# A change to a kernel

A Trainium2 kernel in raw Bass. Each change is traced through the code before it is run; then its result is given, and at the end why.

## The inputs

From the reference program:

~~~python
D_MODEL = 1024
BATCH = 1
SEQ = 512
DEPTH = 2
N_A_LAYERS = DEPTH // 2
N_B_LAYERS = DEPTH - N_A_LAYERS
LRU_WIDTH = D_MODEL * 3 // 2
LRU_BLOCKS = 16
LRU_BLOCK_W = LRU_WIDTH // LRU_BLOCKS
CONV_WIDTH = 4
LRU_C = 8.0
N_Q_HEADS = 16
N_KV_HEADS = 2
GROUP = N_Q_HEADS // N_KV_HEADS
HEAD_DIM = 64
ATT_WIDTH = N_Q_HEADS * HEAD_DIM
WINDOW = 128
BLOCK = 128
EPS = 1e-6
DEPTH_2 = 1
H_NSA = 4
H_DIL = 6
H_SB = 6
DIL_PAIRS = ((128, 1), (512, 4), (2048, 16))
N_DIL_GROUPS = len(DIL_PAIRS)
H_PER_DIL = H_DIL // N_DIL_GROUPS
CMP_LEN = 32
CMP_STRIDE = 16
CMP_HIDDEN = 128
SEL_BLOCK = 64
SEL_TOPK = 16
WIN_NSA = 512
Q_BLOCK = 128
D_FF = 4 * D_MODEL
N_SOFTMAX_HEADS = H_NSA + H_DIL
RMS_EPS = 1e-6
NEG_INF = -1e30
FORCE_BONUS = 1e4
NSA_Q_W = H_NSA * HEAD_DIM
NSA_KV_W = 6 * HEAD_DIM
NSA_GATE_W = 3 * H_NSA
DIL_W = 3 * H_DIL * HEAD_DIM
SB_W = 3 * H_SB * HEAD_DIM
D_PROJ = NSA_Q_W + NSA_KV_W + NSA_GATE_W + DIL_W + SB_W
D_CAT = (H_NSA + H_PER_DIL + H_SB) * HEAD_DIM
def setup_inputs(seed=0):
    out = dict(first_inputs(seed))
    for name, value in second_inputs(seed + 1).items():
        if name != "x":
            out[name + "_2"] = value
    return out
def setup_inputs(seed=0):
    import zlib
    import numpy as np
    out = dict(_drawn_inputs(seed))
    spreads = {}
    factors = {'a_norm_g': 4.885,
     'a_gate_r_b': 8.0,
     'a_gate_i_b': 8.0,
     'kv_norm_g': 8.0,
     'k_norm_g': 8.0,
     'b_norm_g': 8.0,
     'q_norm_g': 8.0,
     'sinks': 27.627,
     'norm_mix_2': 18.774,
     'norm_mlp_2': 27.88,
     'qk_gain_nsa_2': 40.587,
     'qk_gain_dil_2': 53.004,
     'cmp_pe_2': 24.816}
    for name, (base, spread) in spreads.items():
        noise = np.random.default_rng([zlib.crc32(name.encode()), seed]).standard_normal(out[name].shape)
        drawn = base * np.exp(spread * noise) if base else spread * noise
        out[name] = jnp.asarray(drawn.astype(out[name].dtype))
    for name, factor in factors.items():
        out[name] = (out[name] * factor).astype(out[name].dtype)
    return out
~~~

## The kernel

This version passes the check below. Parts that the changes do not touch are left out, as marked.

~~~python
from contextlib import ExitStack
import numpy as np
import concourse.bass as bass
from concourse import mybir
F32 = mybir.dt.float32
F32R = mybir.dt.float32r
ALU = mybir.AluOpType
ACT = mybir.ActivationFunctionType
AX = mybir.AxisListType
P = 128
D = 1024
S = 512
# ... lines 13 to 20 left out
UNIT = 1024
RING = 4
# ... lines 23 to 42 left out
U_G2 = U_G1 + 4
U_G3 = U_G2 + 4
U_OUT2 = U_G3 + 4
U_MLP = U_OUT2 + 8
MLP_CHUNKS = 4
UNITS = U_MLP + 16 * MLP_CHUNKS
U_POOL = U_GB
# ... lines 50 to 55 left out
def source_unit(u):
# ... lines 57 to 65 left out
    for first, count, at in ((U_G1, 4, 4), (U_F0, 1, 8), (U_G2, 4, 9), (U_F1, 1, 17), (U_F4, 1, 18), (U_G4, 4, 19), (U_F2, 2, 23),
                             (U_G3, 4, 25), (U_F3, 2, 29)):
# ... lines 68 to 82 left out
                  ("q", 1), ("k", 1), ("nsa", 4), ("dil", 2), ("sinks", 16), ("pe", 32), ("w2", 2 * HD)]:
    PC[_name] = _at
    _at += _n
NPAR = _at
A_P = 0
A_QRAW, A_SQH = 0, 2048
A_VS, A_KT, A_SG = 4096, 8192, 9728
A_OT, A_BIAS, A_TAB = 14208, 15232, 16512
A_SWA = A_BIAS + 768
A_HID, A_KCR, A_KCD = A_BIAS + 1024, A_BIAS + 1088, A_BIAS + 1152
A_RG = A_OT
A_END = A_TAB + 2048
A_PT1, A_PT2 = 1024, 5504
A_R0, A_R1, A_R2, A_SQG, A_CT, A_RAW = 0, 2048, 3584, 5120, 6656, 7168
A_CT1 = 5120
A_LT = 7552
A_ST = A_BIAS + 512
A_QRAW1 = A_SG + 2048
A_TANH = 2560
A_YT = (3584, A_BIAS + 256)
A_VD, A_VST, A_VN = 8576, 10112, 11648
A_OT2, A_VC4, A_HIDT, A_BIAS4, A_BIASD = 12160, 14208, 14464, 14720, 14720
T_D0, T_D1, T_D2, T_DC, T_STK, T_CMP = 0, 256, 768, 1280, 1792, 1920
NTAB = 2048
ITEMS1 = {-3: ("gate", 4, 8), 14: ("gate", 5, 6), 30: ("gate", 6, 6), 46: ("gate", 7, 6)}
TURNS2 = dict(zip((28, 30, 31, 33, 34, 36, 37, 39, 40, 42, 43, 45),
                  [("q", 0), ("q", 2), ("q", 4), ("k", 0), ("k", 2), ("k", 4), ("q", 1), ("q", 3), ("q", 5), ("k", 1), ("k", 5), ("k", 3)]))
LATE = "nnDnDnnDnDnnDnDnnDnDnnnn"
PIECE_STEPS = {"G1": (0, 1, 2, 3, 4, 5, 6, 7), "G2": (9, 12, 13, 14, 15, 16, 17, 18), "G3": (20, 23, 24, 25, 26, 27, 28, 29)}
PIECES = {step: (name, q // 2, q % 2) for name, steps in PIECE_STEPS.items() for q, step in enumerate(steps)}
# ... lines 113 to 118 stand in the diff
TAILS = {1: {-1: ((0, 0, 6),), 0: ((1, 0, 6), (0, 6, 7), (1, 6, 7)), 1: ((2, 0, 4),), TURN_LAG - 1: ((2, 4, 7), (3, 0, 4))},
         2: {-1: ((0, 0, 4),), 0: ((1, 0, 4),), 1: ((2, 0, 1),), TURN_LAG - 1: ((2, 1, 5), (0, 4, 5), (1, 4, 5))}}
BEGUN = {a: {m: max(end for parts in steps.values() for n, _, end in parts if n == m)
             for m in {n for parts in steps.values() for n, _, _ in parts}} for a, steps in TAILS.items()}
EVAC = {"gate": "D"}
SCORE_BANKS = {1: (0, 1, 2), 2: (0, 1, 2, 7)}
F_UNIT = {0: U_F0, 1: U_F1, 4: U_F4, 2: U_F2, 5: U_F5, 3: U_F3, 6: U_F6}
F_ORDER = (1, 4, 2, 5, 3, 6)
MIX_TILE = {0: 10, 1: 7, 2: 8, 3: 6, 4: 9, 5: 0}
MIX_ORDER = (3, 4, 0, 5, 2, 1)
Q_TILE, KS_TILE, KW_TILE = 2, 4, 5
SLOT2 = {"stick": 0, "nsa": 2, "dil": 2}
def plan():
    seg1 = [("wout", m, "X") for m in range(8)] + [("kv", t, "A") for t in range(4)] + [("ssq", 1, "N")]
    seg1 += [("gate", 0, "D"), ("gate", 1, "D"), ("rstd", 1, "B")] + [("q0", t, "A") for t in range(4)]
    seg1 += [("kT", j, "D") for j in range(2)] + [("q1", t, "A") for t in range(4)]
    seg1 += [("qT", j, "D") for j in range(4)] + [("gate", j, "D") for j in (2, 3)]
    seg1 += [("qT", j, "D") for j in range(4, 8)]
    seg2 = [("bout", m, "X") for m in range(8)] + [("G0", t, "A") for t in range(4)] + [("ssq", 2, "N")]
    seg2 += [("F", 0, "D"), ("rstd", 2, "B"), ("F", 1, "D")] + [("G4", t, "A") for t in range(4)]
    seg2 += [("hid", 0, "A"), ("hid", 1, "A"), ("F", 4, "D")] + [("nT", j, "D") for j in range(6)]
    seg2 += [("hT", 0, "A"), ("F", 2, "D"), ("kc", 0, "A"), ("F", 5, "D"), ("F", 3, "D"), ("kcT", 0, "A"), ("F", 6, "D")]
    pieces = [(name, t) for name in PIECE_STEPS for t in range(TB)]
    seg2 += [(name, t, "A") for name, t in pieces]
    at2 = {key: 7 for key in [("F", 6)] + pieces}
    bank, free, before = {}, {}, {}
    count = {"A": 0, "D": 0}
    for seg, items in ((seg1, ITEMS1), (seg2, {})):
        for i, (name, j, who) in enumerate(seg):
            key = (name, j)
# ... lines 149 to 152 left out
            elif who == "X":
# ... lines 154 to 156 left out
            earlier = [k for k in (item[:2] for item in seg[:i]) if bank[k] == bank[key]]
            before[key] = free[earlier[-1]] if earlier else None
        for key in (item[:2] for item in items.values()):
# ... lines 160 to 162 left out
    last = {bank[item[:2]]: free[item[:2]] for item in seg2}
    return bank, free, before, last
def attention_one():
    batches = [dict(kind="swa", head=h, pair=h // 2, half=h % 2, last=h % 2 == 1) for h in range(16)]
    groups = [dict(b=h, n=n, w=[128 if n == 0 else 256]) for h in range(16) for n in range(TB)]
    return batches, groups
def attention_two():
    def stick(p):
        return [dict(kind="stick", head=2 * p + h, pair=3 + p, half=h, last=h == 1) for h in range(2)]
    def nsa(p):
        return [dict(kind=kind, head=2 * p + h, x=x, pair=p, half=h, last=h == 1 and x == 2)
                for h in range(2) for x, kind in ((1, "sel"), (2, "win"))]
    cmp_ = [dict(kind="cmp", first=n, pair=None, half=0, last=False) for n in (0, 2)]
    dil = [dict(kind="dil", head=h, pair=2, half=h, last=h == 1) for h in range(2)]
# ... lines 177 to 212 left out
        for key in (extra or {}).get(i, ()):
# ... lines 214 to 216 left out
        for key in extra[i]:
# ... lines 218 to 220 left out
def two_block_kernel(nc, x_d, weights_d, params_d, tables_d, swa_d, ident_d, out_d):
    BANK, FREE, BEFORE, LAST_USE = plan()
    ctx = ExitStack()
    with ctx:
# ... lines 225 to 229 left out
        raw = sb("raw", [P, RING, UNIT])
        wh = sb("wh", [P, RING, UNIT], F32R)
        wl = sb("wl", [P, RING, UNIT], F32R)
# ... lines 233 to 244 left out
        hold = sb("hold", [P, 2])
# ... lines 246 to 285 left out
        held = sem("unit_held")
        high_done = sem("high_done")
        split_done = sem("split_done")
        units_done = sem("units_done")
# ... lines 290 to 346 left out
        done[("wout", 7)] = (units_done, U_KV)
        for t in range(4):
            done[("kv", t)] = (units_done, U_GA)
            done[("q0", t)] = (units_done, U_Q1)
            done[("q1", t)] = (units_done, U_GB)
            done[("G0", t)] = (units_done, U_F0)
            done[("G4", t)] = (units_done, U_G4 + 4)
            for n, (name, u) in enumerate((("G1", U_G1), ("G2", U_G2), ("G3", U_G3))):
                done[(name, t)] = (piece_done, 3 * n + t + 1) if t < TB - 1 else (units_done, u + 4)
        for j in range(8):
            u = U_GA + j if j < 2 else U_GB + j - 2
            done[("gate", j)] = (units_done, u + 1)
            done[("bout", j)] = (units_done, U_BOUT + j + 1)
            done[("out2", j)] = (units_done, U_OUT2 + j + 1)
        for j in range(7):
            done[("F", j)] = (units_done, F_UNIT[j] + 1)
        done[("hid", 0)] = done[("hid", 1)] = (units_done, U_F2)
        for key in ([("ssq", 1), ("rstd", 1), ("kT", 0), ("kT", 1)] + [("qT", j) for j in range(8)]
                    + [("ssq", 2), ("rstd", 2)] + [("nT", j) for j in range(6)] + [("hT", 0), ("kc", 0), ("kcT", 0)]
                    + [("ssq", 3), ("rstd", 3)]):
# ... lines 367 to 373 left out
        def _(sp_):
            def load(j, ahead, u):
                if ahead is not None:
                    sp_.wait_ge(split_done, ahead)
                sp_.dma_start(raw[:, j, :], weights_d[u].rearrange("a p n -> (a p) n")).then_inc(loaded[j], 16)
# ... lines 379 to 391 left out
            moved = (U_G0 // RING * RING, -(-U_OUT2 // RING) * RING)
# ... lines 393 to 438 left out
        def make_attention(a):
# ... lines 440 to 475 left out
            pairs = sorted(end_of[b] for b, batch in enumerate(batches) if batch["last"])
# ... lines 477 to 573 left out
            def pe_part(pe, item, tail, behind_scores=None):
                def scores(i):
# ... lines 576 to 584 left out
                    for k, w in enumerate(g["w"]):
# ... lines 586 to 588 left out
                        elif a == 2:
# ... lines 590 to 616 left out
                def values(i):
# ... lines 618 to 620 left out
                    if i == start_of[b]:
                        if ahead_in_bank(b) is not None:
                            pe.wait_ge(*fin_of(ahead_in_bank(b)))
                        elif a == 2:
# ... lines 625 to 637 left out
                def pair_turn(p):
                    for b, batch in enumerate(batches):
                        if batch["pair"] == pair_of[p] and (batch["last"] or batch["kind"] == "dil"):
# ... lines 641 to 655 left out
                for i in range(-LOOK - 1, ng + OUT_LAG):
# ... lines 657 to 674 left out
                    if i in part_at:
# ... lines 676 to 678 left out
                        item(key, range(KD * q // parts, KD * (q + 1) // parts))
                    if a == 2 and i in PIECES:
                        item(*PIECES[i])
                    for m, k0, k1 in TAILS[a].get(i - ng, ()):
                        if k0 > 0:
                            pass
                        elif m < 3:
# ... lines 686 to 689 left out
            def act_part(act, item, behind_scores=None):
# ... lines 691 to 740 left out
                    pr = probs_of(i)[:, 0:g["w"][0]]
                    act.activation(pr, pr, ACT.Exp).then_inc(s["sprobs"], 1)
                def copy_out(i):
                    for c, blocks in groups[i]["chunks"]:
                        if c % 2 == 1 or a == 1:
                            pt_copy(act, c, blocks, lambda o, i_: act.activation(o, i_, ACT.Copy))
                for i in range(-LOOK, ng + OUT_LAG):
                    if 0 <= i + LOOK < ng:
                        soft1(i + LOOK)
                    if a == 2 and i in TAKEN:
                        item(TAKEN[i])
                    if a == 2 and i == F6_HIGH:
                        act.wait_ge(s["scores"], groups[7]["strip0"] + 1)
                        item(("F", "high"))
                    if a == 2 and i == SCALES_AT:
                        item(("scales", 0))
                    if a == 2 and i - 1 in TURNS2:
                        name, m = TURNS2[i - 1]
                        act.wait_ge(*chunk_ready(chunk_of[name, m]))
                        src = B[3 + chunk_of[name, m] % 2][:]
                        scale = hsc[:, 2:3] if name == "q" else par[:, PC["dil"] + 1:PC["dil"] + 2]
                        if DIL_ORDER.index(TURNS2[i - 1]) == 0:
                            act.wait_ge(units_done, U_G3 + 4)
                        act.activation(dil_tile(name, m, 0), src, ACT.Copy, scale=scale)
                        act.activation(doubles[DIL_ORDER.index(TURNS2[i - 1]) % 2].rearrange("p t q -> p (t q)"), src, ACT.Copy,
                                       scale=scale).then_inc(chunk_taken(chunk_of[name, m])[0], 1)
                    if 0 <= i + LOOK - 1 < ng:
                        masked(i + LOOK - 1)
                    if i == -1 and a == 2:
                        behind_scores()
                    if 0 <= i < ng:
# ... lines 772 to 777 stand in the diff
                        if p >= 2:
                            act.wait_ge(s["pair_done"], p - 1)
                        act.activation(th[:, p % 2, :], sg[:, p, :], ACT.Tanh).then_inc(tanh_done, 1)
            last_of_chunk = {c: i for i, g in enumerate(groups) for c, _ in g["chunks"]}
            def pt_copy(eng, c, blocks, copy):
                eng.wait_ge(s["pt_ready"], c + 1)
                earlier = [k for k in range(c - slots, -1, -slots) if k in last_of_chunk]
                if earlier:
                    eng.wait_ge(s["o_done"], last_of_chunk[earlier[0]] + 1)
                n = len(blocks) * P
                copy(pt[:, c % slots, 0:n], B[3 + c % 2][:, 0:n]).then_inc(s[("pt_even", "pt_odd")[c % 2]], 1)
            def dve_part(dve, link, item):
                def bias_part(kind, k):
                    if kind == "dil":
                        return (ar(A_TAB + T_STK, 256), ar(A_R1, 512), ar(A_VC4, 512))[k]
                    return bias[:, 0:256 if kind == "swa" else 512]
                def make_bias(b):
                    kind = b["kind"]
                    if kind == "cmp":
                        for h in range(4):
                            last = dve.tensor_scalar(bias4[:, :, h, :], ar(A_TAB + T_CMP, TB, 32), -slope10(6 + h), None, ALU.mult)
                        link(last)
                        return
                    h = b["head"]
                    if kind == "swa":
                        parts = [(A_SWA - A_TAB, 256, float(np.exp2(np.float32(-8.0 * (h + 1) / 16))))]
                    elif kind in ("sel", "win"):
                        parts = [(T_DC, 512, slope10(6 + h))]
                    else:
                        parts = [(T_D0, 256, slope10(h)), (T_D1, 512, slope10(2 + h)), (T_D2, 512, slope10(4 + h))]
                    for k, (t, w, slope) in enumerate(parts):
                        last = dve.tensor_scalar(bias_part(kind, k), ar(A_TAB + t, w), -slope, None, ALU.mult)
                    link(last)
                def mask1(i):
# ... lines 812 to 823 left out
                    if kind == "cmp":
                        st = g["strip0"]
                        dve.wait_ge(s["scores"], st + 1)
                        for h in range(4):
                            e = dve.tensor_tensor_reduce(pr[:, 32 * h:32 * h + 32], score_bank(st)[:, 32 * h:32 * h + 32],
                                                         bias4[:, n, h, :], -1.0, 1e29, ALU.add, ALU.min, negc[:, n, h:h + 1])
# ... lines 830 to 832 left out
                    for k, w in enumerate(g["w"]):
# ... lines 834 to 843 left out
                        elif kind == "swa":
# ... lines 845 to 847 left out
                        dve.tensor_tensor_reduce(pr[:, 0:w], z, bb, -1.0, init, ALU.add, ALU.min, out_m)\
                           .then_inc(strip_read(st)[0], 1)
                        dve.wait_ge(*strip_read(st))
                def mask2(i):
# ... lines 852 to 859 left out
                    link(dve.tensor_tensor_scan(lt[:, ::-1], pr[:, ::-1], lt[:, ::-1], 0.0, ALU.add, ALU.add))
                    dve.tensor_tensor(pr, z, lt, ALU.subtract).then_inc(strip_read(g["strip0"])[0], 1)
# ... lines 862 to 865 left out
                def divisors(bi):
# ... lines 867 to 878 left out
                    if kind == "dil":
                        link(dve.tensor_reduce(den[:], rsum[:, ring_of[bi], :, :], AX.X, ALU.add))
# ... lines 881 to 884 left out
                def finish(bi):
# ... lines 886 to 908 left out
                    if kind == "swa":
                        dve.wait_ge(s["esum"], bi + 1)
                        dve.wait_ge(s["o_done"], ended)
                        link(dve.tensor_tensor(den[:].unsqueeze(2), ov[:, :, HD:HD + 1], esink[:, bi % 2, :].unsqueeze(2),
                                               ALU.add))
# ... lines 914 to 919 left out
                    if kind in ("sel", "win"):
                        for n in range(TB):
                            e = dve.scalar_tensor_tensor(out=dst[:, n, :], in0=o[:, n, :], scalar=den[:, n:n + 1], in1=dst[:, n, :],
                                                         op0=ALU.mult, op1=ALU.add)
# ... lines 924 to 927 left out
                def pair_out(p):
                    dve.wait_ge(*pair_turned(p))
                    to = batches[groups[pairs[p]]["b"]]["pair"]
                    if a == 1:
# ... lines 932 to 935 left out
                        link(dve.scalar_tensor_tensor(out=yt, in0=th[:, p % 2, :], scalar=1.0, in1=sg[:, p, :],
                                                      op0=ALU.add, op1=ALU.mult))
                        dve.tensor_tensor(yt, B[7][:], yt, ALU.mult).then_inc(s["pair_done"], 1)
                    else:
# ... lines 940 to 943 left out
                        dve.tensor_tensor(yl[:, to, :], src, yh[:, to, :], ALU.subtract).then_inc(chunk_taken(c)[0], 1)
                for i in range(-LOOK, ng + OUT_LAG):
# ... lines 946 to 951 left out
                    if a == 2 and i in (-1, F6_LOW):
                        item(("F", "scale" if i < 0 else "low"))
# ... lines 954 to 959 left out
                    if a == 2 and i in TAKEN:
                        item(TAKEN[i])
                    if a == 1 and 0 <= i - FIN_LAG < ng and i - FIN_LAG == end_of[groups[i - FIN_LAG]["b"]]:
                        finish(groups[i - FIN_LAG]["b"])
                    if a == 1 and i in evac_at:
                        item(evac_at[i])
                    if a == 1 and i - OUT_LAG in pairs:
                        pair_out(pairs.index(i - OUT_LAG))
            def pool_part(pool):
                def dilated_scales():
# ... lines 970 to 977 left out
                    pool.tensor_scalar(v, v, 1.0 / HD, EPS, ALU.mult, ALU.add).then_inc(scale_ask, 1)
# ... lines 979 to 983 left out
                    pool.tensor_scalar(y, y, -0.5, 1.5, ALU.mult, ALU.add).then_inc(scale_step, 1)
# ... lines 985 to 1003 left out
                                       raw_[:, :, m * HD:(m + 1) * HD].unsqueeze(2).to_broadcast([P, TB, 2, HD]),
                                       rq.unsqueeze(3).to_broadcast([P, TB, 2, HD]), ALU.mult).then_inc(dil_doubled, 1)
                def split_dil(k):
                    name, m = DIL_ORDER[k]
                    src = doubles[k % 2].rearrange("p t q -> p (t q)")
                    pool.wait_ge(*chunk_taken(chunk_of[name, m]))
                    pool.wait_ge(dil_doubled, min(k + 2, len(DIL_ORDER)))
                    rows = slice(HD, P) if name == "q" else slice(0, P)
                    pool.tensor_tensor(dil_tile(name, m, name == "k")[rows, :], src[rows, :], dil_tile(name, m, 0)[rows, :],
                                       ALU.subtract).then_inc(dil_split, 1)
                for k in range(len(DIL_ORDER) + 1):
                    if k < len(DIL_ORDER):
                        double(k)
                    if k > 0:
                        split_dil(k - 1)
            return pe_part, act_part, dve_part, len(pairs), lambda p: chunk_taken(chunk_of["pair", p]), pool_part
        def slope10(i):
            return float(np.exp2(np.float32(-8.0) * np.float32(i + 1) / np.float32(10)))
        nsink = sb("nsink", [P, 16])
        ATT1, ATT2 = make_attention(1), make_attention(2)
        @block.gpsimd
        def _(pool):
            pool.memset(hold[:], 0.0).then_inc(held, 1)
            pool.wait_ge(held, 1)
            def split(u, j, lap, first):
                pool.wait_ge(loaded[j], 16 * lap + 16)
                if not first:
                    pool.wait_ge(units_done, u - RING + 1)
                pool.tensor_tensor(hold[:], hold[:], hold[:], ALU.add).then_inc(held, 1)
                pool.tensor_scalar(wh[:, j, :], raw[:, j, :], 1.0, 1.0, ALU.mult, ALU.mult).then_inc(high_done, 1)
                pool.wait_ge(high_done, u + 1)
# ... lines 1035 to 1040 stand in the diff
                    split(u, u % RING, u // RING, u < RING)
                    u += 1
                if (end - u) // RING > 0:
                    with pool.Fori(u // RING, end // RING) as lap:
                        for j in range(RING):
                            split(RING * lap + j, j, lap, False)
                for u in range(max(u, end // RING * RING), end):
                    split(u, u % RING, u // RING, False)
            def split_pair(p):
                yt = ar(A_YT[p % 2], 512)
                pool.wait_ge(att[1]["pair_done"], p + 1)
                pool.tensor_scalar(yh[:, p, :], yt, 1.0, 1.0, ALU.mult, ALU.mult).then_inc(pair_high, 1)
                pool.wait_ge(pair_high, p + 1)
                pool.tensor_tensor(yl[:, p, :], yt, yh[:, p, :], ALU.subtract).then_inc(y_ready, 1)
            assert U_GB + 6 == U_BOUT and len(ITEMS1) == 4
            done_pairs = 0
            last = U_POOL
            pool.wait_ge(split_done, U_POOL)
            for n, step in enumerate(sorted(ITEMS1)):
                while 8 * done_pairs + 7 + TURN_LAG < step:
                    split_pair(done_pairs)
                    done_pairs += 1
                split_units(last, U_BOUT + n + 1)
# ... lines 1064 to 1070 stand in the diff
        def _(pe):
            def three(out, lh, ll, rh, rl, start, stop):
                pe.matmul(out, lh, rh, start=start, stop=False)
                pe.matmul(out, lh, rl, start=False, stop=False)
                return pe.matmul(out, ll, rh, start=False, stop=stop)
            def tile(w, j, k):
                return w[:, j, k * P:(k + 1) * P]
            def feature_major(u, j, out, ah, al, n=KD, ready=None, ks=None, rows=None):
                pe.wait_ge(split_done, u + 1)
                for k in ks or range(n):
                    if ready:
                        pe.wait_ge(ready[0], ready[1] + ready[2] * k)
                    r, y = rows[k] if rows else (k, k)
                    mm = three(out, tile(wh, j, r), tile(wl, j, r), ah[:, y, :], al[:, y, :], k == 0, k == n - 1)
                if k == n - 1:
                    mm.then_inc(units_done, 1)
            def free(key):
                if BEFORE[key]:
                    who, value = BEFORE[key]
                    pe.wait_ge(FREESEM[who], value)
            def token_major(u0, units, width, name, ah, al, ready=None, only=None):
                per = KD // units
                for u in only or range(u0, u0 + units):
                    pe.wait_ge(split_done, u + 1)
                    for kk in range(per):
                        k = (u - u0) * per + kk
                        if ready:
                            pe.wait_ge(ready[0], ready[1] + ready[2] * k)
                        cols = slice(kk * (UNIT // per), kk * (UNIT // per) + width)
                        for t in range(TB):
# ... lines 1101 to 1103 left out
                            mm = three(B[BANK[(name, t)]][:, 0:width], ah[:, k, ts], al[:, k, ts],
                                       wh[:, u % RING, cols], wl[:, u % RING, cols], k == 0, k == KD - 1)
                    mm.then_inc(units_done, 1)
# ... lines 1107 to 1142 left out
            def gate_products(g):
                for r in range(2):
                    u = ri_unit(g, r)
                    pe.wait_ge(split_done, u + 1)
                    for n, (ki, o) in enumerate(GATE_TILES):
# ... lines 1148 to 1153 left out
                        mm = three(B[t % 8][:], tile(wh, u % RING, n), tile(wl, u % RING, n), yh[:, XC[g] + ki, :],
                                   yl[:, XC[g] + ki, :], first, n == 6 or GATE_TILES[n + 1][1] != o)
                    mm.then_inc(units_done, 1)
# ... lines 1157 to 1172 left out
            for k in range(9):
                u = U_WOUT + k
                pe.wait_ge(split_done, u + 1)
                pe.wait_ge(y_ready, k // 3 + 1)
                for m in range(KD):
                    if k == 0 and m >= 2:
                        pe.wait_ge(sig_done, 6 * NG - 6 + m - 1)
                    mm = three(B[m][:], tile(wh, u % RING, m), tile(wl, u % RING, m), yh[:, k, :], yl[:, k, :], k == 0, False)
                mm.then_inc(units_done, 1)
            pe.wait_ge(split_done, U_WOUT + 12)
            pe.wait_ge(y_ready, NG)
            for m in range(KD):
                for k in range(9, 12):
                    u = U_WOUT + k
                    mm = three(B[m][:], tile(wh, u % RING, m), tile(wl, u % RING, m), yh[:, k, :], yl[:, k, :], False, k == 11)
                    if m == KD - 1:
                        mm.then_inc(units_done, 1)
# ... lines 1190 to 1223 left out
            def output_tile(a, m, ks):
                u, n = ((U_BOUT, KD), (U_OUT2, 6))[a - 1]
# ... lines 1226 to 1240 left out
            def f_tile(j, ks=None):
                u = done[("F", j)][1] - 1
                if ks is None or ks[0] == 0:
                    free(("F", j))
                feature_major(u, u % RING, B[BANK[("F", j)]][:], xh, xl, ks=ks)
# ... lines 1246 to 1254 left out
            for q, u in enumerate(U_W1):
                if q == 2:
                    f_tile(4)
                pe.wait_ge(split_done, u + 1)
                for l8 in range(8):
                    l = q * 8 + l8
                    for c in range(2):
                        rows = slice(HD * c, HD * c + HD)
                        cols = slice(l8 * P, (l8 + 1) * P)
                        mm = three(B[BANK[("hid", c)]][0:32, 0:P], ch[rows, l, :], cl[rows, l, :],
                                   wh[rows, u % RING, cols], wl[rows, u % RING, cols], l == 0, l == 31)
                mm.then_inc(units_done, 1)
# ... lines 1267 to 1296 left out
            def piece(name, t, half):
                u0, width = {"G1": (U_G1, 396), "G2": (U_G2, 384), "G3": (U_G3, 384)}[name]
# ... lines 1299 to 1301 left out
                for u in (u0 + 2 * half, u0 + 2 * half + 1):
                    pe.wait_ge(split_done, u + 1)
                    for kk in range(2):
                        k = 2 * (u - u0) + kk
                        cols = slice(512 * kk, 512 * kk + width)
                        mm = three(B[BANK[name, t]][:, 0:width], xh[:, k, ts], xl[:, k, ts], wh[:, u % RING, cols],
                                   wl[:, u % RING, cols], k == 0, k == KD - 1)
                    if t == TB - 1:
                        mm.then_inc(units_done, 1)
# ... lines 1311 to 1325 left out
            def mlp_chunk(c, first, later):
                if first:
                    first_two()
                for i in range(2 if first else 0, KD):
                    if later:
                        pe.wait_ge(up_read, KD * c + i - 3)
                    elif i >= 6:
                        pe.wait_ge(up_read, i - 5)
                    elif i < 4:
# ... lines 1335 to 1341 left out
                for m in range(KD):
                    if later or m >= 4:
                        pe.wait_ge(down_read, KD * c + m - 3)
                    elif m < 2:
# ... lines 1346 to 1354 left out
        def _(act):
# ... lines 1356 to 1369 left out
            def high_half(u):
                act.wait_ge(loaded[u % RING], 16 * (u // RING) + 16)
                if u >= RING:
                    act.wait_ge(units_done, u - RING + 1)
                act.activation(wh[:, u % RING, :], raw[:, u % RING, :], ACT.Copy).then_inc(high_done, 1)
            act.preload_act_table_set("exp_and_others")
            act.wait_ge(in_par, 16)
            high_half(0)
            for k in range(KD):
                high_and_square(0, k, (in_x[k // 2], 16))
                if k == 3:
                    high_half(1)
            high_half(2)
            act.wait_ge(lam_ask, 1)
            act.activation(sp[:, 1, :], sp[:, 1, :], ACT.Exp).then_inc(lam_done, 1)
            high_half(3)
# ... lines 1386 to 1390 left out
            def sigmoid(g, r):
                if r == 0 and 0 < g < NG - 1:
                    act.wait_ge(y_ready, g)
                act.wait_ge(units_done, ri_unit(g, r) + 1)
# ... lines 1395 to 1412 left out
            high_half(4)
            high_half(5)
            conv_high(0, 0)
            high_half(6)
            conv_high(0, 1)
            conv_high(0, 2)
            high_half(7)
            high_half(8)
            for g in range(1, NG):
                b = xb_unit(g, 0)
                high_half(b + 3)
                high_half(b + 4)
                conv_high(g, 0)
                high_half(b + 5)
                conv_high(g, 1)
                high_half(b + 6)
                sigmoid(g - 1, 0)
                conv_high(g, 2)
                high_half(b + 7)
                sigmoid(g - 1, 1)
                high_half(b + 8)
                decay(g - 1)
                high_half(b + 9)
                variance_root(g - 1)
                high_half(b + 10)
            high_half(U_WOUT + 1)
            high_half(U_WOUT + 2)
            sigmoid(NG - 1, 0)
            high_half(U_WOUT + 3)
            sigmoid(NG - 1, 1)
            decay(NG - 1)
            high_half(U_WOUT + 4)
            variance_root(NG - 1)
            for u in range(U_WOUT + 5, U_KV + 1):
                high_half(u)
            for m in range(KD):
                act.wait_ge(x_new, m + 1)
                act.activation(yh[:, m, :], x[:, m, :], ACT.Copy, scale=gain("g_kv", m)).then_inc(xh_ready, 1)
                if m == KD - 1:
                    high_half(U_KV + 1)
                act.activation(ar(A_P, KD, S)[:, m, :], x[:, m, :], ACT.Square).then_inc(sq_ready, 1)
            high_half(U_GA)
            for m in range(KD):
                act.activation(xh[:, m, :], x[:, m, :], ACT.Copy, scale=gain("g_b", m)).then_inc(xh_ready, 1)
            high_half(U_GA + 1)
            root()
            high_half(U_Q0)
            high_half(U_Q0 + 1)
# ... lines 1461 to 1472 left out
            high_half(U_Q0 + 2)
            root(P, TB * 2)
            high_half(U_Q0 + 3)
            take_rstd(1, B[BANK[("rstd", 1)]])
            for u in range(U_Q1, U_Q1 + 4):
                high_half(u)
# ... lines 1479 to 1520 left out
            def stick_high(f):
                p, key = (f - 1) % 3, f >= 4
                st = ar(A_ST, 512)
                act.wait_ge(evac_d, FREE[("F", f)][1])
# ... lines 1525 to 1530 left out
                    wait_done(act, (name, t))
                    act.activation(dst[:, t, :], B[BANK[(name, t)]][:, 0:384], ACT.Copy, scale=rx[:, t:t + 1]).then_inc(evac_a, 1)
            stick_high(1)
            take_values("G4", vst)
            for c in range(2):
                wait_done(act, ("hid", c))
                act.activation(hidt[0:31, c, :], B[BANK[("hid", c)]][0:31, 0:P], ACT.Gelu_apprx_tanh).then_inc(evac_a, 1)
            stick_high(4)
            for j in range(6):
                wait_done(act, ("nT", j))
                act.activation(q_stack(j) if j < 4 else side((KS_TILE, KW_TILE)[j - 4], 0), B[BANK[("nT", j)]][:], ACT.Copy,
                               scale=hsc[:, 1:2] if j < 4 else gain("nsa", j - 2)).then_inc(turned_high, 1)
            wait_done(act, ("hT", 0))
            bk = B[BANK[("hT", 0)]]
            act.activation(hid[:, 0, 0:31], bk[:, 0:31], ACT.Copy)
            act.activation(hid4[:, :, 0:31], bk[:, 32:63].unsqueeze(1).to_broadcast([P, 4, 31]), ACT.Copy).then_inc(evac_a, 1)
            wait_done(act, ("kc", 0))
            bk = B[BANK[("kc", 0)]]
            act.activation(kcr[0:31, :], bk[0:31, 0:HD], ACT.Copy)
            act.activation(ar(A_SQG, HD)[0:31, :], bk[0:31, 0:HD], ACT.Square, accum_out=skc[0:31, :])
            for h in range(4):
                rows = slice(32 * h, 32 * h + 32)
                e = act.activation(vc4[rows, h, :], bk[rows, HD:2 * HD], ACT.Copy)
            e.then_inc(evac_a, 1)
            stick_high(2)
            root(31, 1)
            act.preload_act_table_set("natural_log_exp_and_others")
            stick_high(5)
            stick_high(3)
            wait_done(act, ("kcT", 0))
# ... lines 1561 to 1567 stand in the diff
                    act.activation(v4[:, 1, 0:TB * 12], v4[:, 0, 0:TB * 12], ACT.Ln).then_inc(root_log, 1)
                    act.wait_ge(root_log, 1)
                    act.activation(v4[:, 1, 0:TB * 12], v4[:, 1, 0:TB * 12], ACT.Exp, scale=-0.5).then_inc(scale_root, 1)
                elif name == "G3":
                    take_values("G3", vd, (t,))
                else:
                    wait_done(act, key)
                    bk = B[BANK[key]]
                    act.activation({"G1": r1, "G2": r2}[name][:, t, :], bk[:, 0:384], ACT.Copy)
                    if name == "G1":
                        act.activation(gates[:, t, :], bk[:, 384:396], ACT.Copy, scale=rx[:, t:t + 1]).then_inc(gates_raw, 1)
                    act.wait_ge(heads_summed, 3 + t + TB * (name == "G2"))
                    act.activation(ar(A_CT1, 384), bk[:, 0:384], ACT.Square).then_inc(evac_a, 1)
                    if key == ("G1", TB - 1):
                        act.wait_ge(gates_raw, TB)
                        act.activation(gates[:], gates[:], ACT.Exp, scale=-1.0).then_inc(gates_exp, 1)
            ATT2[1](act, later, lambda: None)
            for m in range(KD):
                high_and_square(3, m, (x_new, 2 * KD + m + 1))
            root()
            up = ar(A_P + 4096, 2, 512)
            sq2 = ar(A_P + 5120, 2, 512)
            def mlp_chunk(c, first):
                for i in range(KD):
                    if first and i == 0:
                        take_rstd(3, B[5])
                    act.wait_ge(up_read, KD * c + i + 1)
                    if not first or i >= 2:
                        act.wait_ge(ff_ready, KD * c + i - 1)
                    act.activation(sq2[:, i % 2, :], up[:, i % 2, :], ACT.Square)
# ... lines 1598 to 1602 left out
        def _(dve):
# ... lines 1604 to 1611 left out
            def rsqrt(rows, cols, y):
# ... lines 1613 to 1618 left out
                link(dve.tensor_scalar(t, t, -0.5, 1.5, ALU.mult, ALU.add))
                return dve.tensor_tensor(y, r, t, ALU.mult)
            def low_part(k, dh, dl, name, high_count):
                dve.wait_ge(xh_ready, high_count)
                dve.scalar_tensor_tensor(out=dl[:, k, :], in0=x[:, k, :], scalar=gain(name, k), in1=dh[:, k, :],
                                         op0=ALU.mult, op1=ALU.subtract).then_inc(xl_ready, 1)
            def add_square(q, k):
                if k > 0:
                    sq = ar(A_P, KD, S)
                    dve.wait_ge(sq_ready, KD * q + k + 1)
                    dve.tensor_tensor(sq[:, 0, :], sq[:, 0, :], sq[:, k, :], ALU.add).then_inc(sq_added, 1)
                    dve.wait_ge(sq_added, (KD - 1) * q + k)
            def token_norm(q, bank):
                wait_done(dve, ("ssq", q))
                dve.tensor_scalar(v4[:, 0, 0:TB], bank[:, 0:TB], 1.0 / D, EPS, ALU.mult, ALU.add).then_inc(ssq_read, 1)
# ... lines 1634 to 1644 left out
            def low_half(u):
                dve.wait_ge(high_done, u + 1)
                dve.tensor_tensor(wl[:, u % RING, :], raw[:, u % RING, :], wh[:, u % RING, :], ALU.subtract)\
                   .then_inc(split_done, 1)
            low_half(0)
            for k in range(0, KD, 2):
# ... lines 1651 to 1653 left out
                if k == 2:
                    low_half(1)
                add_square(0, k)
                add_square(0, k + 1)
            low_half(2)
# ... lines 1659 to 1663 left out
            link(dve.tensor_scalar(s2, s1, 2.0, None, ALU.add))
# ... lines 1665 to 1668 left out
            for c in (15, 13, 11, 9, 7, 5, 3):
                link(dve.scalar_tensor_tensor(out=s3, in0=s3, scalar=1.0 / c, in1=s2, op0=ALU.add, op1=ALU.mult))
            link(dve.scalar_tensor_tensor(out=s3, in0=s3, scalar=1.0, in1=s1, op0=ALU.add, op1=ALU.mult))
            link(dve.tensor_scalar(s0, lam, -1.0, 0.0, ALU.mult, ALU.max))
            link(dve.scalar_tensor_tensor(out=s0, in0=s3, scalar=2.0, in1=s0, op0=ALU.mult, op1=ALU.add))
            link(dve.tensor_scalar(lam, s0, -8.0, None, ALU.mult))
            link(dve.tensor_scalar(nlam, s0, 8.0, None, ALU.mult))
            low_half(3)
# ... lines 1677 to 1683 left out
            def conv(g, i):
                t, xc = 3 * g + i, xcs[g % 2]
                dve.wait_ge(units_done, xb_unit(g, i) + 1)
                dve.tensor_tensor(ub[:, i, 3:515], B[rg_tile(g, "xb", i) % 8][:], rstd[:], ALU.mult).then_inc(xb_evac, 1)
                dve.wait_ge(xb_evac, t + 1)
                link(dve.tensor_scalar(xc[:, i, :], ub[:, i, 0:512], channel(g, i, 0), channel(g, i, 4), ALU.mult, ALU.add))
                for j in range(1, 4):
                    e = dve.scalar_tensor_tensor(out=xc[:, i, :], in0=ub[:, i, j:j + 512], scalar=channel(g, i, j),
                                                 in1=xc[:, i, :], op0=ALU.mult, op1=ALU.add)
# ... lines 1693 to 1695 left out
            def conv_low(g, i):
                dve.wait_ge(xc_high, 3 * g + i + 1)
                dve.tensor_tensor(yl[:, XC[g] + i, :], xcs[g % 2][:, i, :], yh[:, XC[g] + i, :], ALU.subtract).then_inc(xc_ready, 1)
            def gate_out(g, i):
                dve.wait_ge(units_done, gate_unit(g, i) + 1)
# ... lines 1701 to 1704 left out
            def variance(g):
                dve.wait_ge(decay_sq, g + 1)
                dve.scalar_tensor_tensor(out=th3[:], in0=rr[:], scalar=1.0, in1=th3[:], op0=ALU.add, op1=ALU.mult)\
                   .then_inc(var_ready, 1)
            def recurrence(g):
                dve.wait_ge(var_root, g + 1)
                link(dve.tensor_tensor(rg_i[g][:], rg_i[g][:], th3[:], ALU.mult))
                for i in range(3):
                    e = dve.tensor_tensor_scan(rr[:, i, :], aa[:, i, :], rg_i[g][:, i, :], 0.0, ALU.mult, ALU.add)
                link(e)
            def gated_output(g):
                link(dve.tensor_tensor(rr[:], rr[:], gts[g % 2][:], ALU.mult))
                if g == 2:
                    dve.wait_ge(units_done, ri_unit(NG - 1, 1) + 1)
                dve.tensor_scalar(yh[:, 3 * g:3 * g + 3, :], rr[:], 1.0, None, ALU.mult).then_inc(rg_high, 1)
            def output_low(g):
                dve.wait_ge(rg_high, g + 1)
                dve.tensor_tensor(yl[:, 3 * g:3 * g + 3, :], rr[:], yh[:, 3 * g:3 * g + 3, :], ALU.subtract).then_inc(y_ready, 1)
            dve.wait_ge(rstd_ready, 1)
            low_half(4)
            conv(0, 0)
            low_half(5)
            conv(0, 1)
            conv_low(0, 0)
            low_half(6)
# ... lines 1730 to 1732 left out
            low_half(7)
            conv_low(0, 2)
            gate_out(0, 1)
            low_half(8)
            for g in range(1, NG):
                b = xb_unit(g, 0)
                gate_out(g - 1, 2)
                low_half(b + 3)
                if g > 1:
                    recurrence(g - 2)
                low_half(b + 4)
# ... lines 1744 to 1750 left out
                low_half(b + 5)
                conv_low(g, 1)
                conv(g, 2)
                low_half(b + 6)
                conv_low(g, 2)
                low_half(b + 7)
                gated_input(g - 1)
                low_half(b + 8)
                gate_out(g, 0)
                variance(g - 1)
                low_half(b + 9)
                gate_out(g, 1)
                low_half(b + 10)
            gate_out(NG - 1, 2)
            low_half(U_WOUT + 1)
            recurrence(NG - 2)
            low_half(U_WOUT + 2)
            gated_output(NG - 2)
            output_low(NG - 2)
            low_half(U_WOUT + 3)
            gated_input(NG - 1)
            low_half(U_WOUT + 4)
            variance(NG - 1)
            low_half(U_WOUT + 5)
            recurrence(NG - 1)
            low_half(U_WOUT + 6)
            gated_output(NG - 1)
            output_low(NG - 1)
            for u in range(U_WOUT + 7, U_KV + 1):
                low_half(u)
            dve.wait_ge(y_ready, NG)
            for m in range(KD):
                wait_done(dve, ("wout", m))
                dve.tensor_tensor(x[:, m, :], B[m][:], x[:, m, :], ALU.add).then_inc(x_new, 1)
# ... lines 1785 to 1788 left out
            low_half(U_KV + 1)
            for m in range(KD):
                add_square(1, m)
            low_half(U_GA)
            for m in range(KD):
                low_part(m, xh, xl, "g_b", 2 * KD + m + 1)
            low_half(U_GA + 1)
            token_norm(1, B[BANK[("ssq", 1)]])
            low_half(U_Q0)
            low_half(U_Q0 + 1)
            def head_scales(n):
# ... lines 1800 to 1802 left out
                link(dve.tensor_scalar(v4[:, 0, 0:TB * n], v4[:, 0, 0:TB * n], 1.0 / HD, EPS, ALU.mult, ALU.add))
# ... lines 1804 to 1816 left out
            link(dve.tensor_reduce(head_view(0, 2), sqk[:].rearrange("p t (h d) -> p t h d", d=HD), AX.X, ALU.add))
# ... lines 1818 to 1829 left out
            low_half(U_Q0 + 2)
            low_half(U_Q0 + 3)
# ... lines 1832 to 1834 left out
            for u in range(U_Q1, U_Q1 + 4):
                low_half(u)
            sqh = ar(A_SQH, TB, 512)
            def norm_queries(half):
                qr = ar((A_QRAW, A_QRAW1)[half], TB, 512)
                dve.wait_ge(evac_a, FREE[(f"q{half}", TB - 1)][1])
                dve.tensor_reduce(head_view(0, 8), sqh[:].rearrange("p t (h d) -> p t h d", d=HD), AX.X, ALU.add)\
# ... lines 1842 to 1849 left out
            def low_part_of(key, count, dst, high, rows, scale):
                dve.wait_ge(heads_high, count)
                return dve.scalar_tensor_tensor(out=dst[rows, :], in0=B[BANK[key]][rows, :], scalar=scale[rows, :],
                                                in1=high[rows, :], op0=ALU.mult, op1=ALU.subtract)
# ... lines 1854 to 1869 left out
            for m in range(KD):
                wait_done(dve, ("bout", m))
                dve.tensor_tensor(x[:, m, :], B[m][:], x[:, m, :], ALU.add).then_inc(x_new, 1)
# ... lines 1873 to 1878 left out
            def sum_heads(name, count):
                dve.wait_ge(evac_a, FREE[(name, TB - 1)][1])
                dve.tensor_reduce(head_view(0, 6), sqg[:].rearrange("p t (h d) -> p t h d", d=HD), AX.X, ALU.add)\
# ... lines 1882 to 1886 left out
            wait_done(dve, ("F", 0))
            dve.tensor_tensor(ct, B[BANK[("F", 0)]][:], rstd[:], ALU.mult).then_inc(evac_d, 1)
            dve.wait_ge(evac_d, FREE[("F", 0)][1])
# ... lines 1890 to 1894 left out
            for half in range(2):
                e = dve.tensor_tensor(rawc[:, 16 * half:16 * half + 16, 0:31], cv[:, :, half:half + 31],
                                      pe_[:, 16 * half:16 * half + 16].unsqueeze(2).to_broadcast([P, 16, 31]), ALU.add)
# ... lines 1898 to 1900 left out
            dve.tensor_tensor(yl[:, 0:2, :], rc, yh[:, 0:2, :], ALU.subtract).then_inc(cmp_ready, 1)
# ... lines 1902 to 1909 left out
            def scale_f(j):
                wait_done(dve, ("F", j))
                if F_ORDER.index(j):
                    dve.wait_ge(heads_split, F_ORDER.index(j))
                dve.scalar_tensor_tensor(out=st, in0=B[BANK[("F", j)]][:], scalar=HD ** -0.5 if j < 4 else 1.0,
                                         in1=rstd[:], op0=ALU.mult, op1=ALU.mult).then_inc(evac_d, 1)
            def low_f(j):
                dve.wait_ge(pair_halves, F_ORDER.index(j) + 1)
                p = (j - 1) % 3
                if j < 4:
                    e = dve.tensor_tensor(stick_side(p, 0, 1), st, stick_side(p, 0, 0), ALU.subtract)
                else:
                    for which in (1, 2):
                        e = dve.scalar_tensor_tensor(out=stick_side(p, which, 1), in0=st, scalar=sides[:, which - 1:which],
                                                     in1=stick_side(p, which, 0), op0=ALU.mult, op1=ALU.subtract)
                e.then_inc(heads_split, 1)
            link(dve.tensor_reduce(sides[:], ident[:].rearrange("p (c d) -> p c d", c=2), AX.X, ALU.add))
# ... lines 1927 to 1930 left out
            for j in range(6):
                dve.wait_ge(turned_high, j + 1)
                rows = slice(HD, P) if j < 4 else slice(0, P)
                high = q_stack(j) if j < 4 else side((KS_TILE, KW_TILE)[j - 4], 0)
                low = high if j < 4 else side((KS_TILE, KW_TILE)[j - 4], 1)
                scale = hsc[:, 1:2] if j < 4 else gain("nsa", j - 2)
                dve.scalar_tensor_tensor(out=low[rows, :], in0=B[BANK[("nT", j)]][rows, :], scalar=scale[rows, :],
                                         in1=high[rows, :], op0=ALU.mult, op1=ALU.subtract).then_inc(evac_d, 1)
# ... lines 1939 to 1943 left out
            link(dve.tensor_scalar(v4[0:31, 0, 0:1], skc[0:31, :], 1.0 / HD, EPS, ALU.mult, ALU.add))
# ... lines 1945 to 1951 left out
            def item(key):
                name, j = key
                if name == "F":
                    (scale_f if j == "scale" else low_f)(6)
                elif name in ("G1", "G2"):
                    dve.wait_ge(evac_a, FREE[key][1])
                    at = 6 * (name == "G2")
                    dve.tensor_reduce(head_view(0, 12)[:, j, at:at + 6], ar(A_CT1, 384).rearrange("p (h d) -> p h d", d=HD), AX.X,
                                      ALU.add).then_inc(heads_summed, 1)
                    if key == ("G1", TB - 1):
                        dve.wait_ge(gates_exp, 1)
                        link(dve.tensor_scalar(gates[:], gates[:], 1.0, 1e35, ALU.add, ALU.min))
            ATT2[2](dve, link, item)
            for m in range(KD + 1):
                if m < KD:
                    wait_done(dve, ("out2", m))
                    dve.tensor_tensor(x[:, m, :], B[m][:], x[:, m, :], ALU.add).then_inc(x_new, 1)
# ... lines 1969 to 1976 left out
            def mlp_chunk(c, first):
                def relu(i):
                    dve.wait_ge(units_done, U_MLP + 16 * c + i + 1)
# ... lines 1980 to 1983 left out
                def low(i):
                    dve.wait_ge(up_sq, KD * c + i + 1)
                    dve.tensor_tensor(yl[:, i, :], sq2[:, i % 2, :], yh[:, i, :], ALU.subtract).then_inc(ff_ready, 1)
# ... lines 1987 to 1989 left out
                for m in range(KD):
                    dve.wait_ge(units_done, U_MLP + 16 * c + 8 + m + 1)
                    dve.tensor_tensor(x[:, m, :], B[4 + m % 4][:], x[:, m, :], ALU.add).then_inc(down_read, 1)
# ... lines 1993 to 2084 left out
~~~

## The check

Each version is built for the chip and then run in the instruction-level simulator with its race detector on. The run must end, and the outputs must be finite and agree with the reference within bounds. A version can fail by a data race, a semaphore race, a deadlock, NaN or inf, wrong values, a read of memory that it has not written, or a refusal by the build. The simulator fills memory that was never written with NaN and refuses most reads of bytes that still belong to an earlier tile.

## Change 1, to the kernel above

~~~diff
--- before.py
+++ after.py
@@ -113,6 +113,7 @@
 TAKEN = {PIECE_STEPS[name][2 * t + 1] + 1: (name, t) for name in PIECE_STEPS for t in range(TB)}
 GATES_AT = PIECE_STEPS["G1"][-1] + 1
 SCALES_AT = PIECE_STEPS["G2"][-1] + 6
+HIGHS_AT = {PIECE_STEPS[before][6 + n] + 1: (u + 2 * n, u + 2 * n + 1) for before, u in (("G1", U_G2), ("G2", U_G3)) for n in range(2)}
 WIDE_FROM = 36
 F6_HIGH, F6_LOW = 5, 6
 TURN_LAG, OUT_LAG = 5, 6
@@ -772,6 +773,9 @@
                         copy_out(i)
                     if 0 <= i + LOOK - 1 < ng:
                         soft2(i + LOOK - 1)
+                    if a == 2 and i in HIGHS_AT:
+                        for u in HIGHS_AT[i]:
+                            item(("high", u))
                     if a == 1 and i in pairs:
                         p = pairs.index(i)
                         act.wait_ge(evac_d, FREE[("gate", p)][1])
@@ -1035,6 +1039,14 @@
                 pool.tensor_tensor(wl[:, j, 0:512], raw[:, j, 0:512], wh[:, j, 0:512], ALU.subtract)
                 pool.tensor_tensor(wl[:, j, 512:1024], raw[:, j, 512:1024], wh[:, j, 512:1024], ALU.subtract)\
                     .then_inc(split_done, 1)
+            def low_half(u):
+                j = u % RING
+                pool.wait_ge(units_done, u - RING + 1)
+                pool.wait_ge(high_done, u + 1)
+                pool.tensor_tensor(hold[:], hold[:], hold[:], ALU.add).then_inc(held, 1)
+                pool.tensor_tensor(wl[:, j, 0:512], raw[:, j, 0:512], wh[:, j, 0:512], ALU.subtract)
+                pool.tensor_tensor(wl[:, j, 512:1024], raw[:, j, 512:1024], wh[:, j, 512:1024], ALU.subtract)\
+                    .then_inc(split_done, 1)
             def split_units(first, end):
                 u = first
                 while u < end and (u % RING or u < RING):
@@ -1064,7 +1076,9 @@
                 last = U_BOUT + n + 1
             for p in range(done_pairs, 8):
                 split_pair(p)
-            split_units(last, U_OUT2)
+            split_units(last, U_G2)
+            for u in range(U_G2, U_OUT2):
+                low_half(u)
             ATT2[5](pool)
             split_units(U_OUT2, UNITS)
         @block.tensor
@@ -1561,7 +1575,9 @@
             act.activation(kcT[:, 0:31], B[BANK[("kcT", 0)]][:, 0:31], ACT.Copy, scale=gain("nsa", 1)).then_inc(evac_a, 1)
             def later(key):
                 name, t = key
-                if key == ("F", "high"):
+                if name == "high":
+                    high_half(t)
+                elif key == ("F", "high"):
                     stick_high(6)
                 elif name == "scales":
                     act.wait_ge(scale_ask, 1)
~~~

### Trace

1. Hunks in order.
 - `HIGHS_AT`: module dictionary from step to two unit numbers. With `PIECE_STEPS["G1"][6:8]` = 6, 7 and `["G2"][6:8]` = 17, 18 it gives 7: (U_G2, U_G2+1), 8: (U_G2+2, U_G2+3), 18: (U_G3, U_G3+1), 19: (U_G3+2, U_G3+3).
 - `act_part`: after `soft2`, for `a == 2`, calls `item(("high", u))`.
 - Pool: new `low_half(u)`, touching `hold`, `held`, `wl`, `raw`, `wh`, `units_done`, `high_done`, `split_done`.
 - Pool order: `split_units(last, U_G2)`, then eight `low_half` calls, then `ATT2[5]`.
 - `later`: `name == "high"` calls `high_half(t)`, which writes `wh` and increments `high_done`.

2. Names and operands. `U_G2 = U_G1 + 4`, `U_G3 = U_G2 + 4` and `U_OUT2 = U_G3 + 4`, so the eight units are contiguous. The key `("high", u)` unpacks to `name, t`, and the new test comes before any use of `t` as a token tile. `high_half` is defined earlier in the ACT block. `ACT.Copy` from F32 SBUF to F32R SBUF is the instruction already used for earlier units, and the Trainium skill's activation page puts copy in every table set. Pool touches only SBUF. Nothing illegal here.

3. Could `high_done` reach u+1 out of order? ACT's first new call is for U_G2, after `act.wait_ge(units_done, u - RING + 1)` = U_G1+1. PE's G1 pieces run as (t=0,h0),(0,h1),...,(3,h0),(3,h1), and only `t == TB - 1` increments `units_done`. By the h0 piece of t=3, earlier pieces have waited for `split_done` of all four G1 units. Pool has therefore incremented `high_done` to U_G2 before ACT can make it U_G2+1. G3 has the same chain: units_done U_G2+1 needs `split_done` U_G3. Then `low_half(U_G3+3)` waits for `high_done` U_OUT2 before Pool resumes incrementing in `split(U_OUT2, ...)`. The increments are handed over in order.

4. Slots of `wh`, `wl`, `raw`. For U_G2, ACT writes the `wh` slot of U_G1. PE's last read is covered by units_done U_G1+1, and Pool's subtract that read that `wh` is covered by split_done, PE, then units_done. `high_half` waits for `loaded` at 16·(u//RING)+16. Pool's `low_half` reads `raw` only after `high_done`, which inherits that load. `wl` is written after `pool.wait_ge(units_done, u - RING + 1)`. The load side shown, `sp_.wait_ge(split_done, ahead)`, follows the last reader because Pool still increments `split_done` after both halves. These accesses are ordered.

5. Is there a deadlock? PE needs U_G2 and U_G2+1 at step 9, produced by ACT at step 7 after PE step 6. U_G2+2 and +3 are needed at PE step 12, produced at ACT step 8 after PE step 7. For G3 the needs are at steps 20 and 23, produced at ACT steps 18 and 19 after PE steps 17 and 18. ACT step 8 already waits for all of G1 through `TAKEN`, so the wait on U_G1+4 adds nothing new. Pool reaches `ATT2[5]` after ACT step 19, while ACT asks for `scale_ask` at step 24. The wait bodies of PE's attention loop are left out, but the printed order shows no cycle.

6. Now the scratch tensor. `low_half` issues `pool.tensor_tensor(hold[:], hold[:], hold[:], ALU.add).then_inc(held, 1)`: each call reads what the previous call wrote. Which wait lies between two of them? In `split`, the `hold` add is followed by Pool's own `tensor_scalar(...).then_inc(high_done, 1)` and `pool.wait_ge(high_done, u + 1)`. The next add is therefore behind a wait on a later completion of Pool itself.

7. Run `low_half` for U_G2 and U_G2+1. The first call: waits, add on `hold`, two subtracts, with `split_done` incremented by the second. The second call waits for `units_done` ≥ U_G1+2, which PE posts after G1's piece and without U_G2's split. It also waits for `high_done` ≥ U_G2+2, from ACT's `high_half(U_G2+1)`, which depends only on `loaded` and `units_done`. Neither signal follows from the first call's add or its `split_done`. `held` is incremented but the only printed wait on it is `pool.wait_ge(held, 1)` after the memset. The second add's read of `hold` is thus ordered after the first add's write by program order alone.

8. Does program order suffice on Pool? The Trainium skill's GPSIMD page says consecutive Pool instructions are not a barrier between Q7 cores, and warns of stale reads where a different core wrote the bytes. Here both adds are partition-wise, so each core reads its own bytes, and that particular stale-byte mechanism is not established. The race detector's ordering is another matter. The kernel waits on same-engine reads even when partitions match: `memset(hold)` then `wait_ge(held, 1)`; `wh` then `wait_ge(high_done, u + 1)`; `yh[:, p, :]` then `wait_ge(pair_high, p + 1)`. Those waits are strong evidence that an unfenced read after write is reported.

9. Extent. U_G2+1 to +2 and +2 to +3 are the same, as are the three pairs inside G3. Between U_G2+3 and U_G3 the chain split_done, PE, units_done, ACT, high_done closes the gap. The first call, after `split(U_G2 - 1)`, is closed by that split's `high_done` wait. Six adjacent pairs stay open on every schedule. `hold` feeds no output, so the values would not show it.

10. Forecast. The handover of `high_done`, the ring slots and the step margins all hold. The fault likely to be met first is a data race on `hold` between successive Pool adds in `low_half`, at U_G2+1, since moving the high half to ACT removed the Pool self-wait that separated them. The remaining doubt is whether the detector accepts same-engine order for these adds.

Verdict before the run: it fails with a data race (chance of passing: 32 in 100).

### Result

The version failed with a data race.

~~~text
RaceCondition: Single-core race (core 0)
READ(hold) without proper synchronization with prior op WRITE(hold) which is Pool instruction #171, but this READ is only synchronized with Pool instructions through #170.
Prior Instruction I-493 :  PL TensorTensor wait:S[high_done]>=94 out=[dt.float32@hold_set:[[2, 128], [1, 2]]] in=[dt.float32@hold_set:[[2, 128], [1, 2]], dt.float32@hold_set:[[2, 128], [1, 2]]] op=AluOpType.add  update:S[unit_held]++1
Current Instruction I-498 :  PL TensorTensor wait:S[high_done]>=95 out=[dt.float32@hold_set:[[2, 128], [1, 2]]] in=[dt.float32@hold_set:[[2, 128], [1, 2]], dt.float32@hold_set:[[2, 128], [1, 2]]] op=AluOpType.add  update:S[unit_held]++1
~~~

## Trying a fix

Step 7 found this. Prior I-493, Pool #171, is the `hold` add with `high_done` >= 94; Current I-498 is the next call's, with 95, synchronized only through #170. Nothing reads `hold` for a result and `split_pair` waits without such an add, so `low_half` should drop it.

~~~diff
--- before.py
+++ after.py
@@ -1044,5 +1044,4 @@
                 pool.wait_ge(units_done, u - RING + 1)
                 pool.wait_ge(high_done, u + 1)
-                pool.tensor_tensor(hold[:], hold[:], hold[:], ALU.add).then_inc(held, 1)
                 pool.tensor_tensor(wl[:, j, 0:512], raw[:, j, 0:512], wh[:, j, 0:512], ALU.subtract)
                 pool.tensor_tensor(wl[:, j, 512:1024], raw[:, j, 512:1024], wh[:, j, 512:1024], ALU.subtract)\
~~~

`low_half` then touches `raw`, `wh` and `wl` only, and both subtracts stand behind its two waits. The printed wait on `held` asks for 1, which the memset supplies. The add of `split(U_OUT2, ...)` stays behind the `high_done` wait of the last earlier `split`. The remaining risk is a left-out line that counts `held`, or a second race in the left-out load order that the first one hid. Chance of passing: 82 in 100.

The patched version passed the check.

The run confirms that the patched version passes the check, with no second race behind the first; it was not run on a chip. The patch cures the fault by removing the unordered access. It gives up no order that the printed lines need and keeps the move of the high halves to ACT. That nothing reads `hold` for a result holds for the printed lines; for left-out lines it is a guess.

## Why change 1 failed

The deciding rule is the message's: the detector does not accept Pool program order as ordering a read after a write. In the kernel before the change, `split` protected the same add with Pool's own `tensor_scalar`, which incremented `high_done` after it, and the `high_done` wait that followed.

Harm on a chip is not expected (not run): `hold` is memset to 0.0, only added to itself in the printed lines, and the adds are partition-wise, so any value read is 0.

The trace in hindsight. The forecast was right, and by the real cause. Steps 6 and 7 decided it, and its counts of attention steps 7, 8, 18 and 19, of the U_G1+2 target and of the order of `high_done` hold.

Step 8 inferred the detector's rule from the kernel's other waits; the message settles that doubt. Step 9's "Six adjacent pairs stay open on every schedule" rests partly on left-out attention waits: four pairs share one ACT step each, but the two crossing from one ACT step to the next are not shown open by printed lines. The pass of the patched version settles step 5's deadlock question for the simulator.

To carry over. When an instruction that increments a semaphore moves to another engine, check whether a wait on that semaphore also ordered the old engine's own accesses. If that engine reads back what it wrote before the old increment, as with a scratch tensor reused on every call, the read needs another ordering wait or an explicit drain, or the access must go.
